# A change to a kernel

A Trainium2 kernel in raw Bass. Each change is traced through the code before it is run; then its result is given, and at the end why.

## The inputs

From the reference program:

~~~python
D_MODEL = 1024
BATCH = 1
SEQ = 1024
DEPTH = 2
CTX_LEN = 256
GRID_W = 64
HEAD_DIM = 64
GROUP_W = D_MODEL // 4
N_FOURIER_HEADS = GROUP_W // HEAD_DIM
N_Q_HEADS = GROUP_W // HEAD_DIM
N_KV_HEADS = 2
Q_PER_KV = N_Q_HEADS // N_KV_HEADS
KV_W = N_KV_HEADS * HEAD_DIM
WINDOW = 128
ATTN_BLOCK = 128
POOL_WINDOWS = (2, 4, 8, 16)
POOL_CH = GROUP_W // len(POOL_WINDOWS)
N_SGU_HEADS = 4
SGU_HEAD = GROUP_W // N_SGU_HEADS
SGU_CHUNK = 128
N_EXPERT_GROUPS = 4
EXPERTS_PER_GROUP = 8
N_EXPERTS = N_EXPERT_GROUPS * EXPERTS_PER_GROUP
TOP_K_FINE = 2
D_EXPERT = D_MODEL // 2
MOE_BLOCK = 128
ROPE_BASE = 10000.0
LN_EPS = 1e-6
NEG_INF = -1e30
RES_ALPHA = (2 * DEPTH) ** 0.25
INIT_BETA = (8 * DEPTH) ** -0.25
COL_FOURIER = 0
COL_Q = COL_FOURIER + GROUP_W
COL_K = COL_Q + N_Q_HEADS * HEAD_DIM
COL_V = COL_K + KV_W
COL_POOL = COL_V + KV_W
COL_U = COL_POOL + GROUP_W
COL_G = COL_U + GROUP_W
D_IN = COL_G + GROUP_W
kernel_name = 'hybrid_parallel_heads_flow_backbone'
def setup_inputs(seed: int = 0) -> dict:
    key = jax.random.key(seed)
    ks = jax.random.split(key, 24)
    f32 = jnp.float32
    L, D = DEPTH, D_MODEL
    def nrm(k, shape, fan_in, gain=1.0):
        return jax.random.normal(k, shape, f32) * (gain * fan_in ** -0.5)
    def std(k, shape, s=1.0):
        return jax.random.normal(k, shape, f32) * s
    return {
        'x': std(ks[0], (BATCH, SEQ, D)),
        'c': std(ks[1], (BATCH, D)),
        'ctx': std(ks[2], (BATCH, CTX_LEN, D)),
        'c_ctx': std(ks[3], (D,)),
        'w_ada': nrm(ks[4], (L, D, 6 * D), D, 0.5),
        'b_ada': std(ks[5], (L, 6 * D), 0.02),
        'w_in': nrm(ks[6], (L, D, D_IN), D),
        'w_fourier': nrm(ks[7], (L, GROUP_W, GROUP_W), GROUP_W),
        'attn_sink': std(ks[8], (L, N_Q_HEADS)),
        'w_pool': nrm(ks[9], (L, len(POOL_WINDOWS), POOL_CH, POOL_CH), POOL_CH),
        'pool_scale': 1.0 + std(ks[10], (L, GROUP_W), 0.1),
        'w_sgu': nrm(ks[11], (L, N_SGU_HEADS, SGU_CHUNK, SGU_CHUNK), SGU_CHUNK),
        'b_sgu': 1.0 + std(ks[12], (L, N_SGU_HEADS, SGU_CHUNK), 0.1),
        'w_out': nrm(ks[13], (L, D, D), D, INIT_BETA),
        'ln1_g': 1.0 + std(ks[14], (L, D), 0.1),
        'ln1_b': std(ks[15], (L, D), 0.02),
        'w_router_group': nrm(ks[16], (L, D, N_EXPERT_GROUPS), D),
        'w_router_expert': nrm(ks[17], (L, D, N_EXPERT_GROUPS, EXPERTS_PER_GROUP), D),
        'w_exp_gate': nrm(ks[18], (L, N_EXPERTS, D, D_EXPERT), D),
        'w_exp_up': nrm(ks[19], (L, N_EXPERTS, D, D_EXPERT), D),
        'w_exp_down': nrm(ks[20], (L, N_EXPERTS, D_EXPERT, D), D_EXPERT, INIT_BETA),
        'ln2_g': 1.0 + std(ks[21], (L, D), 0.1),
        'ln2_b': std(ks[22], (L, D), 0.02),
    }
def setup_inputs(seed=0):
    import zlib
    import numpy as np
    out = dict(_drawn_inputs(seed))
    spreads = {}
    factors = {'ctx': 8.0,
     'c_ctx': 4.513,
     'b_ada': 5.105,
     'attn_sink': 52.038,
     'pool_scale': 7.255,
     'b_sgu': 8.0}
    for name, (base, spread) in spreads.items():
        noise = np.random.default_rng([zlib.crc32(name.encode()), seed]).standard_normal(out[name].shape)
        drawn = base * np.exp(spread * noise) if base else spread * noise
        out[name] = jnp.asarray(drawn.astype(out[name].dtype))
    for name, factor in factors.items():
        out[name] = (out[name] * factor).astype(out[name].dtype)
    return out
~~~

## The kernel

This version passes the check below. Parts that the changes do not touch are left out, as marked.

~~~python
from contextlib import ExitStack
import numpy as np
import concourse.bass as bass
from concourse import mybir
F32 = mybir.dt.float32
I32 = mybir.dt.int32
BF16 = mybir.dt.bfloat16
ALU = mybir.AluOpType
ACT = mybir.ActivationFunctionType
AX = mybir.AxisListType.X
P = 128
HP = P // 2
D = 1024
KT = D // P
DEPTH = 2
SEQ, CTX = 1024, 256
LT, CT = SEQ // P, CTX // P
NT = LT + CT
HD = 64
NH, NKV = 4, 2
GW = D // 4
C_F, C_Q, C_K, C_V, C_P, C_U = 0, 256, 512, 640, 768, 1024
D_IN = 1536
DE = D // 2
JT = DE // P
# ... lines 26 to 33 stand in the diff
NEG = -1e30
PAD = 8
PL = PAD + SEQ + PAD
PW = PL + PAD + CTX + PAD
K_ID, K_TRI, K_ONE, K_ROT, K_CD, K_SD = (i * P for i in range(6))
# ... lines 39 to 42 left out
K_EW = K_GW + NG
K_IOTA = K_EW + EPG
# ... lines 45 to 47 left out
K_PART = K_NEG + 1
K_UPPER = K_PART + 1
K_N = K_UPPER + 1
def constant_tables():
# ... lines 52 to 67 left out
    before = np.where(r[None, :] >= r[:, None], 0, NEG)
    after = np.where(r[None, :] <= r[:, None], 0, NEG)
    masks = [(full, after), (before, after), (before, full)]
    k[:, K_MASK:K_EDGE] = np.concatenate([np.concatenate(m, 1) for m in masks], 1)
    for g, w in enumerate((2, 4, 8, 16)):
        p, t, n = slice(g % 2 * HD, g % 2 * HD + HD), g // 2, SEQ
        pos = np.concatenate([np.arange(8), np.arange(n - 8, n)])
        k[p, K_EDGE + 16 * t:K_EDGE + 16 * t + 16] = 1 / (np.minimum(pos + w // 2, n) - np.maximum(pos - w // 2, 0))
        k[p, K_IW + t] = 1 / w
    k[:, K_GW:K_GW + NG] = NG - np.arange(NG)
# ... lines 78 to 84 stand in the diff
    tok, freq = np.arange(SEQ), 10000.0 ** (-np.arange(16) / 16)
    rope = np.zeros((P, 2, SEQ))
    for m in range(P):
        place = (tok // HD if m % HD < 32 else tok % HD).astype(float)
# ... lines 89 to 99 left out
    ids = (np.arange(NT)[None, :] * P + r[:, None]).astype(np.int32)
    f = np.float32
    return k.astype(f), rope.astype(f), dft(SEQ).astype(f), dft(CTX)[:, :, :2 * P].astype(f).copy(), ids
class Steps:
    def __init__(self, sem):
        self.sem, self.n, self.base = sem, 0, 0
# ... lines 106 to 108 left out
    def at(self):
        return self.base + self.n
# ... lines 111 to 117 left out
def over(ap, n):
    return ap.unsqueeze(ap.ndim).to_broadcast(list(ap.shape) + [n])
def across(ap, n):
    return ap.unsqueeze(1).to_broadcast([ap.shape[0], n] + list(ap.shape[1:]))
# ... lines 122 to 131 left out
    def sem(name):
        taken.append(nc.alloc_semaphore(name + suffix))
        return taken[-1]
# ... lines 135 to 139 left out
        self.spare = sb(name + "_spare", [P, 1])
# ... lines 141 to 147 left out
def rows_stats(nc, v, s, src, r):
    nc.vector.memset(r.spare[:, :], 0.0)
    for j in range(src.shape[-1] // r.w):
        nc.vector.bn_stats(r.stats[:, j, :], src[:, j * r.w:(j + 1) * r.w]).then_inc(s.sem, s.up())
    v.wait_ge(s.sem, s.at())
# ... lines 153 to 178 left out
def project_first(nc, g, m):
    a, l = g.a, 0
    NC, PC, NW, LEAD = 6 * D // 512, 4, 5, 4
    HK = KT // PC
    CHUNKS = DEPTH * NC
    by_dve = lambda c: c >= LEAD and (c - LEAD) % 2 == 1
    with ExitStack() as ctx:
        sb = lambda n, s, dt=F32: ctx.enter_context(nc.sbuf_tensor(f"{n}_{l}", s, dt))
        sem = semaphores(nc, ctx, f"_proj{l}")
        psum = lambda n, s: ctx.enter_context(nc.psum_tensor(f"{n}_{l}", s, F32))
# ... lines 189 to 196 left out
        T = psum("turned", [P, KT, P])
        A, B, C, Dk = psum("bankA", [P, 512]), psum("bankB", [P, 512]), psum("bankC", [P, 4, P]), psum("bankD", [P, P])
        M = [psum(f"ada_ps{i}", [P, 512]) for i in range(2)]
# ... lines 200 to 454 left out
def project_again(nc, g, m, l):
    a = g.a
    with ExitStack() as ctx:
        sb = lambda n, s, dt=F32: ctx.enter_context(nc.sbuf_tensor(f"{n}_{l}", s, dt))
        sem = semaphores(nc, ctx, f"_proj{l}")
        psum = lambda n, s: ctx.enter_context(nc.psum_tensor(f"{n}_{l}", s, F32))
# ... lines 461 to 490 left out
                def step(t, q):
                    if not (t >= NT - 2):
                        sp.wait_ge(used, t + 1)
                        sp.wait_ge(turned, t + 1)
                        fetch(t + 2, q)
# ... lines 496 to 515 left out
                def step(t, q):
                    if not (t >= NT - 2):
                        norm_power(nc, pool, g, c_norm, t + 2)
                        norm_power(nc, pool, g, x_norm, t + 2)
                    if not kv_only(t):
                        norm_power(nc, pool, g, v_norm, t)
# ... lines 522 to 546 left out
                def step(t, q):
                    last = t == NT - 1
                    if not last:
                        modulate(t + 1, 1 - q)
                    if not (t >= NT - 2):
                        normalise(t + 2, q)
                    v.wait_ge(c_done, t + 1)
                    kdst = (m.kT, P) if not stream(t) else (m.kcT, -LT * P)
                    pdst = PAD if not stream(t) else PL + PAD - LT * P
                    if kv_only(t):
                        nc.vector.tensor_copy(m.kcT[:, at_tile(t, P, -LT * P)], C[:, 2, :]).then_inc(c_free, 1)
                    else:
                        nc.vector.tensor_copy(m.qT[:, :, at_tile(t)], C[:, 0:2, :])
                        nc.vector.tensor_copy(kdst[0][:, at_tile(t, P, kdst[1])], C[:, 2, :])
                        nc.vector.tensor_copy(m.pT[:, 0, at_tile(t, P, pdst)], C[:, 3, :]).then_inc(c_free, 1)
                        v.wait_ge(d_done, t + 1)
                        nc.vector.tensor_copy(m.pT[:, 1, at_tile(t, P, pdst)], Dk[:, :]).then_inc(d_free, 1)
                        v.wait_ge(a_free, t + 2)
                        sg = m.sg[:, t, :]
                        rows_norm(nc, v, s, sg, sg, v_norm, t).then_inc(s.sem, s.up())
# ... lines 567 to 583 left out
                def step(t, q):
                    if not kv_only(t):
                        act.wait_ge(a_done, t + 1)
                        nc.scalar.activation(m.u[:, :, at_tile(t)], A[:, 0:GW].rearrange("p (j n) -> p j n", j=2), ACT.Gelu)
                        nc.scalar.activation(m.sg[:, t, :], A[:, GW:2 * GW], ACT.Gelu).then_inc(a_free, 1)
                    act.wait_ge(b_done, t + 1)
                    vb = 1 if not stream(t) else 2
                    if not kv_only(t):
                        nc.scalar.activation(m.a[:, t, :], B[:, 0:GW], ACT.Copy)
                    nc.scalar.activation(m.v[:, t + vb, :], B[:, GW:GW + P], ACT.Copy).then_inc(b_free, 1)
                    if not (t == NT - 1):
                        modulate(t + 1, 1 - q)
                    if t + 2 < NT:
                        gating(t + 2, q)
# ... lines 598 to 614 left out
                def step(t, q):
                    pe.wait_ge(mod_a, t + 1)
                    pe.wait_ge(mod_v, t + 1)
                    h = hT[q]
                    if not kv_only(t):
                        pe.wait_ge(a_free, t + 1)
                        pe.wait_ge(ug_ld, 16)
                        for j in range(2):
                            run(A[:, j * P:(j + 1) * P], lambda k: w[:, k, C_U + j * P:C_U + (j + 1) * P], lambda k: h[:, k, :])
                        run(A[:, GW:2 * GW], lambda k: h[:, k, :], lambda k: w[:, k, C_U + GW:D_IN]).then_inc(a_done, 1)
                    pe.wait_ge(b_free, t + 1)
                    pe.wait_ge(w_ld, 32)
                    if not kv_only(t):
                        run(B[:, 0:GW], lambda k: h[:, k, :], lambda k: w[:, k, C_F:C_Q])
                    run(B[:, GW:GW + P], lambda k: h[:, k, :], lambda k: w[:, k, C_V:C_P]).then_inc(b_done, 1)
                    if not (t == NT - 1):
                        turn(t + 1, 1 - q)
                    pe.wait_ge(c_free, t + 1)
                    if not kv_only(t):
                        for j in range(2):
                            run(C[:, j, :], lambda k: w[:, k, C_Q + j * P:C_Q + (j + 1) * P], lambda k: h[:, k, :])
                    i = run(C[:, 2, :], lambda k: w[:, k, C_K:C_V], lambda k: h[:, k, :])
                    if not kv_only(t):
                        i = run(C[:, 3, :], lambda k: w[:, k, C_P:C_P + P], lambda k: h[:, k, :])
                    i.then_inc(c_done, 1)
                    if not kv_only(t):
                        pe.wait_ge(d_free, t + 1)
                        run(Dk[:, :], lambda k: w[:, k, C_P + P:C_U], lambda k: h[:, k, :]).then_inc(d_done, 1)
# ... lines 643 to 649 left out
        sb = lambda n, s, dt=F32: ctx.enter_context(nc.sbuf_tensor(f"{n}_{l}", s, dt))
        sem = semaphores(nc, ctx, f"_trans{l}")
# ... lines 652 to 844 left out
def attend(nc, g, m, l):
    a = g.a
    N = NT if l < DEPTH - 1 else LT
    BW = 3 * P
    KW = BW + CTX
    with ExitStack() as ctx:
        sb = lambda n, s, dt=F32: ctx.enter_context(nc.sbuf_tensor(f"{n}_{l}", s, dt))
        sem = semaphores(nc, ctx, f"_att{l}")
# ... lines 853 to 867 left out
        S = psum("scores", [P, 2, 512])
# ... lines 869 to 871 left out
        Y = psum("proj", [P, 2, 512])
# ... lines 873 to 890 left out
        turn_of, turns = {}, [0, 0]
# ... lines 892 to 901 left out
        with nc.Block() as block:
# ... lines 903 to 1150 left out
            def _(pe):
# ... lines 1152 to 1180 left out
                def values(t, pair):
# ... lines 1182 to 1187 left out
                    for j in js:
                        block = t + j if j < 3 else LT + 2 + j - 3
                        for kv in range(NKV):
                            mm = nc.tensor.matmul(O[kv * HD:(kv + 1) * HD, pair, :], m.v[:, block, kv * HD:(kv + 1) * HD], pT[pair][:, kv, j, :],
                                                  start=j == js[0], stop=j == 4)
                    mm.then_inc(pv_done, 1)
                def gate(t):
                    if t:
                        pe.wait_ge(o_ready, t)
                    for h in range(NH):
                        mm = nc.tensor.matmul(O[h % 2 * HD:(h % 2 + 1) * HD, 2 + h // 2, :], m.sg[:, t, h * HD:(h + 1) * HD], ws[:, h, :], start=True, stop=True)
                    mm.then_inc(gate_full, 1)
                def spread_den(t):
                    pe.wait_ge(diag_ready, t + 1)
                    for pair in range(2):
                        for kv in range(NKV):
                            mm = nc.tensor.matmul(O[kv * HD:(kv + 1) * HD, 2 + pair, :], g.k[:, K_ONE:K_ONE + HD], dg[:, 2 * kv + pair, :], start=True, stop=True)
                    mm.then_inc(rb_full, 1)
                def project_half(u, half):
                    if u:
                        pe.wait_ge(y_used, 2 * u - 1 + half)
# ... lines 1209 to 1211 left out
                    for j, (k, rows) in enumerate(mix):
# ... lines 1213 to 1216 left out
                        mm = nc.tensor.matmul(Y[:, half, :], rows, wo[:, k, half * 512:(half + 1) * 512], start=j == 0, stop=j == KT - 1)
                    mm.then_inc((y0_full, y1_full)[half], 1)
# ... lines 1219 to 1222 left out
                def router(u):
# ... lines 1224 to 1232 left out
                    for k in range(KT):
                        o = k % 2 * HD
                        mm = nc.tensor.matmul(T[b][o:o + NR, 0, :], wr[:, k, :], hT[:, k, :], start=k < 2, stop=k >= KT - 2)
                    mm.then_inc(r_full, 1)
# ... lines 1237 to 1270 left out
                router_rows(N - 1)
def route_and_experts(nc, g, l):
    a = g.a
# ... lines 1274 to 1280 stand in the diff
        sem = semaphores(nc, ctx, f"_moe{l}")
        psum = lambda n, s: ctx.enter_context(nc.psum_tensor(f"{n}_{l}", s, F32))
        G, E = g.logits[:, 0:N, 0:NG], g.logits[:, 0:N, NG:NR].rearrange("p t (g e) -> p t g e", g=NG)
# ... lines 1284 to 1286 left out
        top = [sb(f"fine_top{k}", [P, N]) for k in range(2)]
        tie, eoh = sb("fine_tie", [P, N]), [sb(f"fine_hot{k}", [P, N, EPG]) for k in range(2)]
# ... lines 1289 to 1321 stand in the diff
        wd = [sb(f"w_down{i}", [P, JT, D]) for i in range(2)]
        idx, dst = [sb(f"rows_idx{i}", [P, 1], I32) for i in range(2)], [sb(f"y_idx{i}", [P, 1], I32) for i in range(2)]
        xg = [sb(f"rows{i}", [P, D]) for i in range(2)]
        by = lambda x, n: x.rearrange("p (a b) -> p a b", b=n)
        xT = [by(room[0][:, 0:D], P), by(room[0][:, D:D + D // 2], HP)]
# ... lines 1327 to 1330 left out
        T = psum("rows_turned", [P, KT, P])
        H = [psum(f"gate_up{i}", [P, 4, P]) for i in range(2)]
# ... lines 1333 to 1341 stand in the diff
        g_in, u_in, d_in = ([sem(f"{n}_in{i}") for i in range(2)] for n in ("gate", "up", "down"))
        copied, rows_in, rows_clear = sem("idx_copied"), [sem(f"rows_in{i}") for i in range(2)], sem("rows_clear")
# ... lines 1344 to 1349 left out
        def each_turn(eng, body):
            eng.wait_ge(table_ready, 1)
            n = eng.value_load(tab[0:1, 4 * TC:4 * TC + 1], min_val=TURNS_MIN, max_val=TURNS_MAX)
# ... lines 1353 to 1355 left out
        with nc.Block() as block:
            @block.sync
            def _(sp):
                def weights(i):
                    for q in range(2):
# ... lines 1361 to 1368 left out
                        for o, (n, s) in enumerate((("w_exp_gate", g_in), ("w_exp_up", u_in))):
                            src = a[n][l][bass.ds(e, 1)].rearrange("a (p k) n -> p (a k) n", k=KT)
                            sp.dma_start(wgu[q][:, o, :, :], src, cond=new).then_inc(s[q], 16)
# ... lines 1372 to 1375 left out
                        src = a["w_exp_down"][l][bass.ds(e, 1)].rearrange("a (j p) n -> p (a j) n", p=P)
                        sp.dma_start(wd[q][:, :, :], src, cond=new).then_inc(d_in[q], 16)
                each_turn(sp, weights)
            @block.gpsimd
            def _(pool):
# ... lines 1381 to 1383 left out
                pool.wait_ge(slots_ready, 1)
# ... lines 1385 to 1387 left out
                def fetch(i, q):
                    rows = slice(0, P if q == 0 else HP)
                    nc.gpsimd.tensor_copy(idx[q][:, :], tok[:, q, bass.ds(i, 1)]).then_inc(s.sem, s.up())
                    pool.wait_ge(s.sem, s.at())
# ... lines 1392 to 1395 left out
                def store(i, q):
                    nc.gpsimd.tensor_copy(dst[q][:, :], name_i[:, q, bass.ds(i, 1)]).then_inc(s.sem, s.up())
                    pool.wait_ge(s.sem, s.at())
# ... lines 1399 to 1427 left out
            def _(v):
                s = Steps(v_step)
                step = lambda i: i.then_inc(s.sem, s.up())
                done = lambda: v.wait_ge(s.sem, s.at())
                tt, red, sts, ts = nc.vector.tensor_tensor, nc.vector.tensor_reduce, nc.vector.scalar_tensor_tensor, nc.vector.tensor_scalar
# ... lines 1433 to 1450 left out
                for k in range(2):
# ... lines 1452 to 1457 left out
                    step(red(tie[:, :], eoh[k][:, :, :], AX, ALU.max))
                    done()
                    step(tt(eoh[k][:, :, :], eoh[k][:, :, :], over(tie[:, :], EPG), ALU.is_equal))
                    done()
                    for j in range(NG):
                        step(tt(hot[k][:, :, j, :], over(goh[:, :, j], EPG), eoh[k][:, :, :], ALU.mult))
                    if k == 0:
                        step(sts(sel[:, :, :], eoh[0][:, :, :], -1e38, sel[:, :, :], ALU.mult, ALU.add))
                    done()
                chosen = [h[:, :, :, :].rearrange("p t g e -> p t (g e)") for h in hot]
                tt(both[:, :, :], chosen[0], chosen[1], ALU.add).then_inc(hot_ready, 1)
# ... lines 1469 to 1496 stand in the diff
                    sh, to = 1 << i, ends[i % 2]
                    step(nc.vector.tensor_copy(to[:, :, 0:sh], src[:, :, 0:sh]))
                    step(tt(to[:, :, sh:NE], src[:, :, sh:NE], src[:, :, 0:NE - sh], ALU.add))
                    done()
                    src = to
                step(tt(give[:, :], src[:, LONG, NE - 1:NE], src[:, SHORT, NE - 1:NE], ALU.subtract))
                done()
                step(ts(give_i[:, :], give[:, :], 0.0, 171.0, ALU.max, ALU.mult))
                done()
                step(ts(give_i[:, :], give_i[:, :], 9, None, ALU.arith_shift_right))
# ... lines 1507 to 1509 left out
                step(ts(moved[:, :], src[:, 2, :], give[:, 0:1], None, ALU.min))
                done()
                step(tt(ends_n[:, LONG, :], src[:, LONG, :], moved[:, :], ALU.subtract))
# ... lines 1513 to 1646 stand in the diff
                done()
                step(tt(gsum[:, :], gsum[:, :], esum[:, :], ALU.mult))
# ... lines 1649 to 1660 left out
                def products(i):
                    for j in range(JT):
                        v.wait_ge(silu_done, i * 4 + j + 1)
                        nc.vector.tensor_tensor(hid[:, j, :], silu[:, j % 2, :], H[j % 2][:, 1, :], ALU.mult).then_inc(hid_done, 1)
                    turn_copy(i, 1)
                    v.wait_ge(silu_s_done, i + 1)
                    nc.vector.tensor_tensor(hid_s[:, :], silu_s[:, :], Hs[:, 1, :], ALU.mult).then_inc(hid_s_done, 1)
# ... lines 1668 to 1671 left out
            def _(act):
# ... lines 1673 to 1676 left out
                def outputs(i):
                    for j in range(JT):
                        act.wait_ge(h_full, i * 4 + j + 5)
                        nc.scalar.activation(silu[:, j % 2, :], H[j % 2][:, 0, :], ACT.Silu).then_inc(silu_done, 1)
                    act.wait_ge(yo_free[0], i + 1)
                    for h in range(2):
                        act.wait_ge(y_full, i * 2 + h + 3)
                        nc.scalar.activation(yo[:, h * 512:(h + 1) * 512], Y[:, h, :], ACT.Copy).then_inc(y_done, 1)
                    act.wait_ge(hs_full, i + 2)
                    nc.scalar.activation(silu_s[:, :], Hs[:, 0, :], ACT.Silu).then_inc(silu_s_done, 1)
                    act.wait_ge(hid_s_turned, i + 1)
                    nc.scalar.activation(hidT_s[:, :, :], Ts[:, 0:2, :], ACT.Copy).then_inc(hidT_s_ready, 1)
                    act.wait_ge(yo_free[1], i + 1)
                    act.wait_ge(ys_full, i + 2)
                    nc.scalar.activation(yo_s[:, :], Y[:, 0, :], ACT.Copy).then_inc(ys_done, 1)
                each_turn(act, outputs)
            @block.tensor
            def _(pe):
                pe.nop().then_inc(h_full, 4)
                pe.nop().then_inc(hs_full, 1)
                pe.nop().then_inc(y_full, 2)
                pe.nop().then_inc(ys_full, 1)
# ... lines 1699 to 1707 stand in the diff
                mm.then_inc(turns_listed, 1)
                pe.wait_ge(slots_hot, 3)
# ... lines 1710 to 1720 stand in the diff
                    if ks[0] == 0:
                        pe.wait_ge(rows_in[q], i * 16 + 16)
                        if q:
                            take_wait(pe, taken)
                    rows = P if q == 0 else HP
                    for k in ks:
                        tr = nc.tensor.transpose(T[:, k, 0:rows], xg[q][0:rows, k::KT], g.k[0:rows, K_ID:K_ID + rows])
                    if ks[-1] == KT - 1:
                        tr.then_inc(turned[q], 1)
                def experts(i):
                    pe.wait_ge(xT_ready[0], i + 1)
                    pe.wait_ge(g_in[0], i * 16 + 16)
                    for j in range(JT):
                        pe.wait_ge(hid_done, i * 4 + j + 1)
                        for o in range(2):
                            if j == 0 and o == 1:
                                pe.wait_ge(u_in[0], i * 16 + 16)
                            for k in range(KT):
                                mm = nc.tensor.matmul(H[j % 2][:, o, :], wgu[0][:, o, k, j * P:(j + 1) * P], xT[0][:, k, :], start=k == 0, stop=k == KT - 1)
                        mm.then_inc(h_full, 1)
# ... lines 1741 to 1744 left out
                    for h in range(2):
                        pe.wait_ge(y_done, i * 2 + h + 1)
                        for j in range(JT):
                            mm = nc.tensor.matmul(Y[:, h, :], hid[:, j, :], wd[0][:, j, h * 512:(h + 1) * 512], start=j == 0, stop=j == JT - 1)
                        mm.then_inc(y_full, 1)
# ... lines 1750 to 1753 left out
                    for k in range(KT):
                        for c in range(2):
                            mm = nc.tensor.matmul(Hs[c * HP:(c + 1) * HP, :, :], xT[1][:, k, :], wgu[1][:, :, k, c * 2 * P:(c + 1) * 2 * P], start=k == 0, stop=k == KT - 1)
                    mm.then_inc(hs_full, 1)
# ... lines 1758 to 1766 left out
                    for j in range(JT):
                        for h in range(2):
                            mm = nc.tensor.matmul(Y[h * HP:(h + 1) * HP, 0, :], hidT_s[:, j % 2, j // 2 * HP:(j // 2 + 1) * HP], wd[1][:, j, h * 512:(h + 1) * 512],
                                                  start=j == 0, stop=j == JT - 1)
                    mm.then_inc(ys_full, 1)
                turn(0, 0, range(KT))
                each_turn(pe, experts)
def finish(nc, g):
    l = DEPTH - 1
    with ExitStack() as ctx:
        sb = lambda n, s, dt=F32: ctx.enter_context(nc.sbuf_tensor(f"{n}_end", s, dt))
        sem = semaphores(nc, ctx, "_end")
        psum = lambda n, s: ctx.enter_context(nc.psum_tensor(f"{n}_end", s, F32))
        ya, yb = sb("ya", [P, LT, D]), sb("yb", [P, LT, D])
        g2, ln2 = sb("g2", [P, D]), sb("ln2", [P, 2, D])
        diag = sb("gate_diag", [P, LT, 2, P])
        mv, rstd = sb("mean_var", [P, LT, 2]), sb("deviation", [P, LT])
        stats, spare = sb("norm_stats", [P, 2, 6]), sb("norm_spare", [P, 1])
        S = [psum(f"gated_sum{i}", [P, 2, 512]) for i in range(2)]
# ... lines 1786 to 1873 left out
        def sb(name, shape, dt=F32):
            return ctx.enter_context(nc.sbuf_tensor(name, shape, dt))
# ... lines 1876 to 1880 left out
        g.ids = sb("token_ids", [P, NT], I32)
# ... lines 1882 to 1934 left out
~~~

## The check

Each version is built for the chip and then run in the instruction-level simulator with its race detector on. The run must end, and the outputs must be finite and agree with the reference within bounds. A version can fail by a data race, a semaphore race, a deadlock, NaN or inf, wrong values, a read of memory that it has not written, or a refusal by the build. The simulator fills memory that was never written with NaN and refuses most reads of bytes that still belong to an earlier tile. The race detector takes semaphore waits and drains, with what follows from them, as order. Queue order serves between TensorE's matmuls and transposes, except in the row-tile case below; on another engine it does not order a compute instruction's write after an earlier compute instruction's read, whatever the distance. It also counts as data races, when nothing orders them, two engines on one PSUM bank and 32-partition quadrant, reads included; two matmuls from different row tiles of one tiling mode into one bank and quadrant; and two Pool instructions in which different Q7 cores both read or both write the same 16 partitions, the cores being counted from each operand's start partition. A wait on an engine's compute instruction covers its earlier compute instructions. Most reads of SBUF or PSUM bytes last written under another tensor's name are refused, padding included.

## Change 1, to the kernel above

~~~diff
--- before.py
+++ after.py
@@ -26,8 +26,8 @@
 NG, EPG = 4, 8
 NE = NG * EPG
 NR = NG + NE
-NTURNS = 44
-NOWHERE = float(1 << 20)
+NTURNS = 28
+NO_NAME = 4096.0
 SCALE = float(HD) ** -0.5
 ALPHA = float((2 * DEPTH) ** 0.25)
 EPS = 1e-6
@@ -78,7 +78,7 @@
     k[:, K_EW:K_EW + EPG] = EPG - np.arange(EPG)
     k[:, K_IOTA:K_IOTA + P] = r
     k[:, K_PART] = r
-    k[:, K_UPPER] = r // HP
+    k[:, K_UPPER] = 2 * NO_NAME + r // HP
     k[:, K_NH] = -0.5
     k[:, K_EPS] = EPS
     k[:, K_NEG] = -1
@@ -1274,7 +1274,7 @@
     N = NT if l < DEPTH - 1 else LT
     CB = N * P // P
     TURNS_MIN = N * P * 2 // (P + HP)
-    TURNS_MAX = max(N * P * 2 // (HP + 1), (N * P * 2 // P + NE + 1) // 2)
+    TURNS_MAX = NTURNS - 2
     TC = NTURNS
     with ExitStack() as ctx:
         sb = lambda n, s, dt=F32: ctx.enter_context(nc.sbuf_tensor(f"{n}_{l}", s, dt))
@@ -1289,33 +1289,30 @@
         ediff, eexp, esum = sb("fine_diff", [P, N]), sb("fine_exp", [P, N]), sb("fine_sum", [P, N])
         hot = [sb(f"expert_hot{k}", [P, N, NG, EPG]) for k in range(2)]
         both = sb("expert_both", [P, N, NE])
-        tot = sb("running_total", [P, N, NE])
-        counts = sb("expert_tokens", [P, 2, NE])
-        cmp_n, parts = sb("count_cmp", [P, 2, NE, CB]), sb("expert_parts", [P, 3, NE])
+        count_i = sb("expert_tokens", [P, 2, NE], I32)
+        parts = sb("expert_parts", [P, 3, NE])
         ends = [sb(f"part_end{i}", [P, 3, NE]) for i in range(2)]
-        whole, moved, ends_n = sb("no_short", [P, NE]), sb("longs_halved", [P, NE]), sb("part_end_new", [P, 2, NE])
+        moved, ends_n = sb("longs_halved", [P, NE]), sb("part_end_new", [P, 2, NE])
         give, give_i = sb("to_halve", [P, 1]), sb("to_halve_i", [P, 1], I32)
         begin = sb("part_start", [P, 2, NE])
         half, turns, cmp_t = sb("half_parts", [P, 1]), sb("turns", [P, 1]), sb("turn_cmp", [P, TC])
-        spare, gap = sb("spare_long", [P, 1]), sb("late_gap", [P, 1])
-        late, late_by, lift, limit = sb("late", [P, NE]), sb("late_by", [P, NE]), sb("short_lift", [P, NE]), sb("long_tokens", [P, NE])
-        line, diag, col = sb("lines", [P, 5, NE]), sb("line_diag", [NE, 5, NE]), sb("line_col", [NE, 5])
+        spare, gap, gap0 = sb("spare_long", [P, 1]), sb("late_gap", [P, 1]), sb("late_gap_base", [P, 1])
+        late, lift0, lift, limit = sb("late", [P, NE]), sb("short_lift_base", [P, NE]), sb("short_lift", [P, NE]), sb("long_tokens", [P, NE])
+        line, col = sb("lines", [P, 5, NE]), sb("line_col", [NE, 5])
         late_in, early, per_e = sb("late_in", [P, NE]), sb("early", [P, NE]), sb("turn_of_expert", [NE, 2, TC])
         tab_f, tab = sb("table_f", [1, 4 * TC + 1]), sb("table", [1, 4 * TC + 1], I32)
-        pre, val, short = sb("rank", [P, N, NE]), sb("place_all", [P, N, NE]), sb("is_short", [P, N, NE])
+        val, short = sb("place_all", [P, N, NE]), sb("is_short", [P, N, NE])
         ranks = sb("ranks", [P, 2, 2, N])
-        rank_i, rank_f = sb("rank_i", [P, 2, N], I32), sb("rank_f", [P, 2, N])
-        place_f, place_i = sb("place_f", [P, 2, N]), sb("place_i", [P, 2, N], I32)
+        rank_i, place_i = sb("rank_i", [P, 2, N], I32), sb("place_i", [P, 2, N], I32)
         bits_i, bits_f = [sb(f"place_{n}", [P, 2, N], I32) for n in ("turn", "row")], [sb(f"place_{n}_f", [P, 2, N]) for n in ("turn", "row")]
-        bits_s, second = sb("place_row_short", [P, 2, N]), sb("second_short", [P, 2, N])
+        bits_s, second, second_i = sb("place_row_short", [P, 2, N]), sb("second_short", [P, 2, N]), sb("second_short_i", [P, 2, N], I32)
         names, digit_i, digit = sb("slot_names", [P, N, 2], I32), sb("slot_digit_i", [P, 2, N, 2], I32), sb("slot_digit", [P, 2, N, 2])
         name_hot = sb("name_hot", [P, N, 2, 2, TC], BF16)
         long_hot, short_hot = sb("long_hot", [P, N, 2, P], BF16), sb("short_hot", [P, N, 2, HP], BF16)
         room = [sb(f"room{i}", [P, (20 - 4 * i) * P]) for i in range(2)]
         picked = [room[0][:, k * 2 * N * NE:(k + 1) * 2 * N * NE].rearrange("p (a t e) -> p a t e", a=2, t=N) for k in range(2)]
         turn_hot = room[1][:, 0:N * 2 * TC].rearrange("p (t k n) -> p t k n", t=N, k=2)
-        empty, low = sb("slot_empty", [P, 2, TC]), sb("slot_low", [P, 2, TC])
-        name_f, name_i, half_i = sb("slot_name_f", [P, 2, TC]), sb("slot_name", [P, 2, TC], I32), sb("slot_half", [P, 1])
+        low, name_f, tok_f, name_i = sb("slot_low", [P, 2, TC]), sb("slot_name_f", [P, TC]), sb("slot_token_i", [P, TC], I32), sb("slot_name", [P, 2, TC], I32)
         tok = sb("slot_token", [P, 2, TC], I32)
         waited, taken, rows_seen = sem("waited"), sem("taken"), sem("rows_seen")
         wgu = [sb(f"w_gate_up{i}", [P, 2, KT, DE]) for i in range(2)]
@@ -1333,9 +1330,11 @@
         Y = psum("down", [P, 2, 512])
         Hs, Ts = psum("gate_up_short", [P, 2, 2 * P]), psum("hid_turned", [P, 4, P])
         flat = lambda x: x[:, :, :].rearrange("p a b -> p (a b)")
-        before, total = flat(Hs)[:, 0:N * NE], flat(Ts)[:, 0:N * NE]
-        tab_ps, name_ps = H[1][0:1, :, 0:TC], flat(H[0])[:, 0:4 * TC].rearrange("p (j i t) -> p j i t", j=2, i=2)
+        before, total = flat(Hs)[:, 0:N * NE].rearrange("p (t e) -> p t e", t=N), flat(Ts)[:, 0:NE]
+        col_ps = flat(Ts)[0:NE, 2 * P:2 * P + 5]
+        tab_ps, name_ps = H[1][0:1, :, 0:TC], [b[:, 0:2 * TC].rearrange("p (i t) -> p i t", i=2) for b in (flat(H[0]), Y[:, 0, :])]
         v_step, exp_in, exp_out, hot_ready, counted, prefixed = sem("v_step"), sem("exp_in"), sem("exp_out"), sem("hot_ready"), sem("counted"), sem("prefixed")
+        lines_ready, lines_turned = sem("lines_ready"), sem("lines_turned")
         per_e_ready, turns_listed = sem("per_e_ready"), sem("turns_listed")
         table_ready, slots_hot, slots_summed, slots_ready = (
             sem(n) for n in ("table_ready", "slots_hot", "slots_summed", "slots_ready"))
@@ -1469,28 +1468,26 @@
                 step(tt(ediff[:, :], top[1][:, :], top[0][:, :], ALU.subtract))
                 done()
                 nc.vector.engine_nop().then_inc(exp_in, 1)
-                r = lambda x: x.rearrange("p (t e) -> p t e", t=N)
-                v.wait_ge(counted, 1)
-                step(nc.vector.tensor_copy(tot[:, :, :], r(total)))
-                done()
-                for t in range(1, N):
-                    step(tt(tot[:, t, :], tot[:, t, :], tot[:, t - 1, :], ALU.add))
-                    done()
-                step(nc.vector.tensor_copy(counts[:, 0, :], tot[:, N - 1, :]))
-                step(ts(counts[:, 1, :], tot[:, N - 1, :], -float(HP), None, ALU.add))
-                done()
-                for j in range(2):
-                    step(sts(cmp_n[:, j, :, :], across(g.k[:, K_IOTA:K_IOTA + CB], NE), float(P), over(counts[:, j, :], CB), ALU.mult, ALU.is_lt))
-                done()
-                step(red(parts[:, 0:2, :], cmp_n[:, :, :, :], AX, ALU.add))
-                done()
+                for k in range(2):
+                    step(ts(names[:, :, k], g.ids[:, 0:N], 2.0, float(k), ALU.mult, ALU.add))
+                done()
+                step(ts(digit_i[:, 0, :, :], names[:, :, :], 6, None, ALU.arith_shift_right))
+                step(ts(digit_i[:, 1, :, :], names[:, :, :], HP - 1, None, ALU.bitwise_and))
+                done()
+                step(ts(digit[:, 0, :, :], digit_i[:, 0, :, :], float(HP), -NO_NAME, ALU.mult, ALU.add))
+                step(nc.vector.tensor_copy(digit[:, 1, :, :], digit_i[:, 1, :, :]))
                 SHORT, LONG = 0, 1
                 step(nc.vector.memset(begin[:, :, 0:1], 0.0))
-                step(tt(parts[:, SHORT, :], parts[:, SHORT, :], parts[:, LONG, :], ALU.subtract))
-                done()
-                step(ts(whole[:, :], parts[:, SHORT, :], 0.0, None, ALU.is_equal))
-                done()
-                step(sts(parts[:, 2, :], parts[:, LONG, :], 1.0, whole[:, :], ALU.min, ALU.mult))
+                v.wait_ge(counted, 1)
+                step(ts(count_i[:, 0, :], total, float(P - 1), None, ALU.add))
+                step(ts(count_i[:, 1, :], total, float(HP - 1), None, ALU.add))
+                done()
+                step(ts(count_i[:, :, :], count_i[:, :, :], 7, None, ALU.arith_shift_right))
+                done()
+                step(tt(parts[:, SHORT, :], count_i[:, 0, :], count_i[:, 1, :], ALU.subtract))
+                step(nc.vector.tensor_copy(parts[:, LONG, :], count_i[:, 1, :]))
+                done()
+                step(sts(parts[:, 2, :], parts[:, LONG, :], 1.0, parts[:, SHORT, :], ALU.min, ALU.is_gt))
                 done()
                 src = parts
                 for i in range(5):
@@ -1513,134 +1510,125 @@
                 step(sts(ends_n[:, SHORT, :], moved[:, :], 2.0, src[:, SHORT, :], ALU.mult, ALU.add))
                 done()
                 src = ends_n
+                step(tt(half[:, :], src[:, SHORT, NE - 1:NE], src[:, LONG, NE - 1:NE], ALU.add))
                 step(nc.vector.tensor_copy(begin[:, :, 1:NE], src[:, :, 0:NE - 1]))
-                done()
+                step(ts(gap0[:, :], src[:, LONG, NE - 1:NE], 2.0 * P, -float(P), ALU.mult, ALU.add))
+                step(nc.vector.tensor_copy(line[:, 1, :], src[:, LONG, :]))
+                done()
+                step(sts(cmp_t[:, :], g.k[:, K_IOTA:K_IOTA + TC], 2.0, half[:, 0:1].to_broadcast([P, TC]), ALU.mult, ALU.is_lt))
                 step(tt(parts[:, 0:2, :], src[:, :, :], begin[:, :, :], ALU.subtract))
-                done()
-                step(tt(half[:, :], src[:, SHORT, NE - 1:NE], src[:, LONG, NE - 1:NE], ALU.add))
+                step(ts(lift0[:, :], begin[:, SHORT, :], 2.0 * P, float(P), ALU.mult, ALU.add))
+                done()
+                step(red(turns[:, :], cmp_t[:, :], AX, ALU.add))
                 step(ts(limit[:, :], parts[:, LONG, :], float(P), None, ALU.mult))
-                step(nc.vector.tensor_copy(line[:, 1, :], src[:, LONG, :]))
-                done()
-                step(ts(half[:, :], half[:, :], 0.5, None, ALU.mult))
+                step(sts(lift0[:, :], src[:, LONG, :], -2.0 * P, lift0[:, :], ALU.mult, ALU.add))
+                done()
+                step(tt(turns[:, :], turns[:, :], src[:, LONG, NE - 1:NE], ALU.max))
                 step(nc.vector.tensor_copy(line[:, 0, :], begin[:, LONG, :]))
-                step(ts(late_in[:, :], begin[:, SHORT, :], 1.0, None, ALU.add))
-                done()
-                step(tt(cmp_t[:, :], g.k[:, K_IOTA:K_IOTA + TC], half[:, 0:1].to_broadcast([P, TC]), ALU.is_lt))
-                done()
-                step(red(turns[:, :], cmp_t[:, :], AX, ALU.add))
-                done()
-                step(tt(turns[:, :], turns[:, :], src[:, LONG, NE - 1:NE], ALU.max))
-                done()
+                step(nc.vector.tensor_copy(line[:, 2, :], begin[:, SHORT, :]))
+                done()
+                step(sts(gap[:, :], turns[:, :], -2.0 * P, gap0[:, :], ALU.mult, ALU.add))
+                step(sts(late[:, :], begin[:, SHORT, :], turns[:, 0:1], parts[:, SHORT, :], ALU.is_ge, ALU.mult))
                 step(tt(spare[:, :], src[:, LONG, NE - 1:NE], turns[:, :], ALU.subtract))
-                step(tt(late[:, :], begin[:, SHORT, :], turns[:, 0:1].to_broadcast([P, NE]), ALU.is_ge))
-                done()
-                step(ts(gap[:, :], spare[:, :], 2.0 * P, -float(P), ALU.mult, ALU.add))
-                step(tt(late[:, :], late[:, :], parts[:, SHORT, :], ALU.mult))
-                step(tt(late_in[:, :], late_in[:, :], spare[:, 0:1].to_broadcast([P, NE]), ALU.add))
-                step(nc.vector.tensor_copy(line[:, 2, :], begin[:, SHORT, :]))
-                done()
-                step(tt(late_by[:, :], late[:, :], gap[:, 0:1].to_broadcast([P, NE]), ALU.mult))
-                step(tt(line[:, 3, :], late_in[:, :], late[:, :], ALU.mult))
+                done()
+                step(sts(lift[:, :], late[:, :], gap[:, 0:1], lift0[:, :], ALU.mult, ALU.add))
+                step(ts(late_in[:, :], begin[:, SHORT, :], spare[:, 0:1], 1.0, ALU.add, ALU.add))
                 step(tt(early[:, :], parts[:, SHORT, :], late[:, :], ALU.subtract))
                 done()
-                step(tt(line[:, 4, :], line[:, 2, :], early[:, :], ALU.add))
-                step(sts(lift[:, :], begin[:, SHORT, :], 2.0 * P, late_by[:, :], ALU.mult, ALU.add))
-                done()
-                step(sts(lift[:, :], src[:, LONG, :], -2.0 * P, lift[:, :], ALU.mult, ALU.add))
-                step(tt(diag[:, :, :], line[0:NE, :, :], across(g.k[0:NE, K_ID:K_ID + NE], 5), ALU.mult))
-                done()
-                step(ts(lift[:, :], lift[:, :], float(P), None, ALU.add))
-                step(red(col[:, :], diag[:, :, :], AX, ALU.add))
-                done()
+                tt(line[:, 3, :], late_in[:, :], late[:, :], ALU.mult).then_inc(lines_ready, 1)
+                tt(line[:, 4, :], begin[:, SHORT, :], early[:, :], ALU.add).then_inc(lines_ready, 1)
+                v.wait_ge(prefixed, 1)
+                step(tt(short[:, :, :], before, across(limit[:, :], N), ALU.is_ge))
+                step(sts(val[:, :, :], across(begin[:, LONG, :], N), 2.0 * P, before, ALU.mult, ALU.add))
+                done()
+                step(tt(short[:, :, :], short[:, :, :], across(lift[:, :], N), ALU.mult))
+                done()
+                step(tt(val[:, :, :], val[:, :, :], short[:, :, :], ALU.add))
+                for k in range(2):
+                    step(tt(picked[k][:, 0, :, :], chosen[k], before, ALU.mult))
+                done()
+                for k in range(2):
+                    step(tt(picked[k][:, 1, :, :], chosen[k], val[:, :, :], ALU.mult))
+                v.wait_ge(lines_turned, 1)
+                step(nc.vector.tensor_copy(col[:, :], col_ps))
+                done()
+                for k in range(2):
+                    step(red(ranks[:, k, :, :], picked[k][:, :, :, :], AX, ALU.add))
+                placed = s.at()
                 iota0, iota1 = (g.k[0:NE, K_IOTA + j:K_IOTA + j + TC] for j in range(2))
                 step(ts(per_e[:, 0, :], iota0, col[:, 0:1], None, ALU.is_ge))
                 step(ts(per_e[:, 1, :], iota0, col[:, 2:3], None, ALU.is_ge))
-                done()
+                listed = s.at()
+                v.wait_ge(s.sem, placed)
+                step(nc.vector.tensor_copy(rank_i[:, :, :], ranks[:, :, 0, :]))
+                step(tt(place_i[:, :, :], ranks[:, :, 0, :], ranks[:, :, 1, :], ALU.add))
+                placed = s.at()
+                v.wait_ge(s.sem, listed)
+                step(sts(per_e[:, 0, :], iota0, col[:, 1:2], per_e[:, 0, :], ALU.is_lt, ALU.mult))
+                listed = s.at()
                 sts(per_e[:, 1, :], iota0, col[:, 4:5], per_e[:, 1, :], ALU.is_lt, ALU.mult).then_inc(per_e_ready, 1)
-                step(sts(per_e[:, 0, :], iota0, col[:, 1:2], per_e[:, 0, :], ALU.is_lt, ALU.mult))
-                done()
+                v.wait_ge(s.sem, placed)
+                step(ts(rank_i[:, :, :], rank_i[:, :, :], P - 1, None, ALU.bitwise_and))
+                placed = s.at()
+                v.wait_ge(s.sem, listed)
                 sts(per_e[:, 0, :], iota1, col[:, 3:4], per_e[:, 0, :], ALU.is_equal, ALU.add).then_inc(per_e_ready, 1)
+                v.wait_ge(s.sem, placed)
+                step(tt(place_i[:, :, :], place_i[:, :, :], rank_i[:, :, :], ALU.subtract))
+                placed = s.at()
                 step(nc.vector.tensor_copy(tab_f[:, 4 * TC:4 * TC + 1], turns[0:1, :]))
+                v.wait_ge(s.sem, placed)
+                step(ts(bits_i[0][:, :, :], place_i[:, :, :], 8, None, ALU.arith_shift_right))
+                step(ts(bits_i[1][:, :, :], place_i[:, :, :], 2 * P - 1, None, ALU.bitwise_and))
+                done()
+                step(ts(second_i[:, :, :], bits_i[1][:, :, :], float(P + HP), None, ALU.is_ge))
+                step(ts(second[:, :, :], bits_i[1][:, :, :], float(P + HP), None, ALU.is_ge))
+                step(ts(bits_s[:, :, :], bits_i[1][:, :, :], -float(P), None, ALU.add))
+                step(nc.vector.tensor_copy(bits_f[1][:, :, :], bits_i[1][:, :, :]))
+                done()
+                step(tt(bits_f[0][:, :, :], bits_i[0][:, :, :], second_i[:, :, :], ALU.add))
+                step(sts(bits_s[:, :, :], second[:, :, :], -float(HP), bits_s[:, :, :], ALU.mult, ALU.add))
+                placed = s.at()
                 v.wait_ge(turns_listed, 1)
                 t_of = tab_f[:, 0:2 * TC].rearrange("p (q t) -> p q t", q=2)
                 f_of = tab_f[:, 2 * TC:4 * TC].rearrange("p (q t) -> p q t", q=2)
                 step(nc.vector.tensor_copy(t_of, tab_ps[:, 0:2, :]))
-                done()
                 step(nc.vector.tensor_copy(f_of[:, :, 0:1], tab_ps[:, 2:4, 0:1]))
-                step(tt(f_of[:, :, 1:TC], t_of[:, :, 1:TC], t_of[:, :, 0:TC - 1], ALU.not_equal))
-                done()
-                step(tt(f_of[:, :, 1:TC], f_of[:, :, 1:TC], tab_ps[:, 2:4, 1:TC], ALU.mult))
-                done()
-                nc.vector.tensor_copy(tab[:, :], tab_f[:, :]).then_inc(table_ready, 1)
-                v.wait_ge(prefixed, 1)
-                step(nc.vector.tensor_copy(pre[:, 0, :], r(before)[:, 0, :]))
-                step(tt(pre[:, 1:N, :], r(before)[:, 1:N, :], tot[:, 0:N - 1, :], ALU.add))
-                done()
-                step(tt(short[:, :, :], pre[:, :, :], across(limit[:, :], N), ALU.is_ge))
-                step(sts(val[:, :, :], across(begin[:, LONG, :], N), 2.0 * P, pre[:, :, :], ALU.mult, ALU.add))
-                done()
-                step(tt(short[:, :, :], short[:, :, :], across(lift[:, :], N), ALU.mult))
-                done()
-                step(tt(val[:, :, :], val[:, :, :], short[:, :, :], ALU.add))
-                done()
-                for k in range(2):
-                    step(tt(picked[k][:, 0, :, :], chosen[k], pre[:, :, :], ALU.mult))
-                    step(tt(picked[k][:, 1, :, :], chosen[k], val[:, :, :], ALU.mult))
-                done()
-                for k in range(2):
-                    step(red(ranks[:, k, :, :], picked[k][:, :, :, :], AX, ALU.add))
-                done()
-                step(nc.vector.tensor_copy(rank_i[:, :, :], ranks[:, :, 0, :]))
-                step(tt(place_f[:, :, :], ranks[:, :, 0, :], ranks[:, :, 1, :], ALU.add))
-                done()
-                step(ts(rank_i[:, :, :], rank_i[:, :, :], P - 1, None, ALU.bitwise_and))
-                done()
-                step(nc.vector.tensor_copy(rank_f[:, :, :], rank_i[:, :, :]))
-                done()
-                step(tt(place_f[:, :, :], place_f[:, :, :], rank_f[:, :, :], ALU.subtract))
-                done()
-                step(nc.vector.tensor_copy(place_i[:, :, :], place_f[:, :, :]))
-                done()
-                step(ts(bits_i[0][:, :, :], place_i[:, :, :], 8, None, ALU.arith_shift_right))
-                step(ts(bits_i[1][:, :, :], place_i[:, :, :], 2 * P - 1, None, ALU.bitwise_and))
-                for k in range(2):
-                    step(ts(names[:, :, k], g.ids[:, 0:N], 2.0, k + 1.0, ALU.mult, ALU.add))
-                done()
-                step(ts(digit_i[:, 0, :, :], names[:, :, :], 6, None, ALU.arith_shift_right))
-                step(ts(digit_i[:, 1, :, :], names[:, :, :], HP - 1, None, ALU.bitwise_and))
-                done()
-                step(nc.vector.tensor_copy(digit[:, :, :, :], digit_i[:, :, :, :]))
-                for i in range(2):
-                    step(nc.vector.tensor_copy(bits_f[i][:, :, :], bits_i[i][:, :, :]))
-                step(ts(bits_s[:, :, :], bits_i[1][:, :, :], -float(P), None, ALU.add))
-                step(ts(second[:, :, :], bits_i[1][:, :, :], float(P + HP), None, ALU.is_ge))
-                done()
-                step(tt(bits_f[0][:, :, :], bits_f[0][:, :, :], second[:, :, :], ALU.add))
-                step(sts(bits_s[:, :, :], second[:, :, :], -float(HP), bits_s[:, :, :], ALU.mult, ALU.add))
-                done()
+                listed = s.at()
+                v.wait_ge(s.sem, placed)
                 wide = lambda x, n: over(x[:, :, :].rearrange("p k t -> p t k"), n)
                 iota = lambda c, n: g.k[:, c:c + n].unsqueeze(1).unsqueeze(1).to_broadcast([P, N, 2, n])
                 step(tt(turn_hot[:, :, :, :], iota(K_IOTA, TC), wide(bits_f[0], TC), ALU.is_equal))
+                placed = s.at()
+                v.wait_ge(s.sem, listed)
+                step(tt(f_of[:, :, 1:TC], t_of[:, :, 1:TC], t_of[:, :, 0:TC - 1], ALU.not_equal))
+                listed = s.at()
                 tt(short_hot[:, :, :, :], iota(K_IOTA, HP), wide(bits_s, HP), ALU.is_equal).then_inc(slots_hot, 1)
-                done()
+                v.wait_ge(s.sem, listed)
+                step(tt(f_of[:, :, 1:TC], f_of[:, :, 1:TC], tab_ps[:, 2:4, 1:TC], ALU.mult))
+                listed = s.at()
+                v.wait_ge(s.sem, placed)
                 for i in range(2):
                     tt(name_hot[:, :, :, i, :], turn_hot[:, :, :, :], over(digit[:, i, :, :], TC), ALU.mult).then_inc(slots_hot, 1)
-                tt(long_hot[:, :, :, :], iota(K_IOTA, P), wide(bits_f[1], P), ALU.is_equal).then_inc(slots_hot, 1)
+                v.wait_ge(s.sem, listed)
+                nc.vector.tensor_copy(tab[:, :], tab_f[:, :]).then_inc(table_ready, 1)
+                for h in range(2):
+                    t = slice(h * (N // 2), (h + 1) * (N // 2))
+                    tt(long_hot[:, t, :, :], iota(K_IOTA, P)[:, t, :, :], wide(bits_f[1], P)[:, t, :, :], ALU.is_equal).then_inc(slots_hot, 1)
                 v.wait_ge(slots_summed, 1)
-                step(nc.vector.tensor_copy(low[:, :, :], name_ps[:, :, 1, :]))
-                done()
-                step(sts(name_f[:, :, :], name_ps[:, :, 0, :], float(HP), low[:, :, :], ALU.mult, ALU.add))
-                done()
-                step(ts(empty[:, :, :], name_f[:, :, :], 0.0, NOWHERE, ALU.is_equal, ALU.mult))
-                done()
-                step(sts(name_f[:, :, :], name_f[:, :, :], -1.0, empty[:, :, :], ALU.add, ALU.add))
-                done()
-                step(nc.vector.tensor_copy(name_i[:, :, :], name_f[:, :, :]))
-                done()
-                step(ts(tok[:, :, :], name_i[:, :, :], 1, None, ALU.arith_shift_right))
-                step(sts(name_f[:, 1, :], name_f[:, 1, :], 2.0, g.k[:, K_UPPER:K_UPPER + 1].to_broadcast([P, TC]), ALU.mult, ALU.add))
-                done()
-                nc.vector.tensor_copy(name_i[:, 1, :], name_f[:, 1, :]).then_inc(slots_ready, 1)
+                step(nc.vector.tensor_copy(low[:, 1, :], name_ps[1][:, 1, :]))
+                done()
+                step(tt(name_f[:, :], name_ps[1][:, 0, :], low[:, 1, :], ALU.add))
+                done()
+                step(ts(tok_f[:, :], name_f[:, :], NO_NAME, None, ALU.add))
+                step(sts(name_i[:, 1, :], name_f[:, :], 2.0, g.k[:, K_UPPER:K_UPPER + 1].to_broadcast([P, TC]), ALU.mult, ALU.add))
+                done()
+                step(ts(tok[:, 1, :], tok_f[:, :], 1, None, ALU.arith_shift_right))
+                v.wait_ge(slots_summed, 2)
+                step(nc.vector.tensor_copy(low[:, 0, :], name_ps[0][:, 1, :]))
+                done()
+                step(sts(name_i[:, 0, :], name_ps[0][:, 0, :], NO_NAME, low[:, 0, :], ALU.add, ALU.add))
+                done()
+                ts(tok[:, 0, :], name_i[:, 0, :], 1, None, ALU.arith_shift_right).then_inc(slots_ready, 1)
                 v.wait_ge(exp_out, 2)
                 step(red(gsum[:, :], gexp[:, :, :], AX, ALU.add))
                 step(ts(esum[:, :], eexp[:, :], 1.0, None, ALU.add))
@@ -1699,9 +1687,18 @@
                 pe.nop().then_inc(y_done, 2)
                 pe.nop().then_inc(ys_done, 1)
                 pe.wait_ge(hot_ready, 1)
-                m = both[:, :, :].rearrange("p t e -> p (t e)")
-                nc.tensor.matmul(total, g.k[:, K_ONE:K_ONE + P], m, start=True, stop=True).then_inc(counted, 1)
-                nc.tensor.matmul(before, g.k[:, K_TRI:K_TRI + P], m, start=True, stop=True).then_inc(prefixed, 1)
+                ones = g.k[:, K_ONE:K_ONE + P]
+                for t in range(N):
+                    mm = nc.tensor.matmul(total, ones, both[:, t, :], start=t == 0, stop=t == N - 1)
+                mm.then_inc(counted, 1)
+                nc.tensor.matmul(before, g.k[:, K_TRI:K_TRI + P], both[:, :, :], start=True, stop=False)
+                for u in range(N - 1):
+                    mm = nc.tensor.matmul(before[:, u + 1:N, :], ones, across(both[:, u, :], N - 1 - u), start=False, stop=u == N - 2)
+                mm.then_inc(prefixed, 1)
+                pe.wait_ge(lines_ready, 2)
+                for j in range(5):
+                    mm = nc.tensor.matmul(col_ps[:, j:j + 1], line[:, j, :], g.k[:, K_ID:K_ID + 1], start=True, stop=True)
+                mm.then_inc(lines_turned, 1)
                 pe.wait_ge(per_e_ready, 2)
                 for j, c in enumerate((K_PART, K_ONE)):
                     mm = nc.tensor.matmul(tab_ps[:, 2 * j:2 * j + 2, :], g.k[0:NE, c:c + 1], per_e[:, :, :], start=True, stop=True)
@@ -1710,11 +1707,13 @@
                 both_k = [(t, k) for t in range(N) for k in range(2)]
                 for n, (t, k) in enumerate(both_k):
                     for h in range(2):
-                        mm = nc.tensor.matmul(name_ps[h * HP:(h + 1) * HP, 1, :, :], short_hot[:, t, k, :], name_hot[:, t, k, :, :],
+                        mm = nc.tensor.matmul(name_ps[1][h * HP:(h + 1) * HP, :, :], short_hot[:, t, k, :], name_hot[:, t, k, :, :],
                                               start=n == 0, stop=n == 2 * N - 1)
-                pe.wait_ge(slots_hot, 4)
+                mm.then_inc(slots_summed, 1)
                 for n, (t, k) in enumerate(both_k):
-                    mm = nc.tensor.matmul(name_ps[:, 0, :, :], long_hot[:, t, k, :], name_hot[:, t, k, :, :], start=n == 0, stop=n == 2 * N - 1)
+                    if n % N == 0:
+                        pe.wait_ge(slots_hot, 4 + n // N)
+                    mm = nc.tensor.matmul(name_ps[0], long_hot[:, t, k, :], name_hot[:, t, k, :, :], start=n == 0, stop=n == 2 * N - 1)
                 mm.then_inc(slots_summed, 1)
                 pe.wait_ge(slots_ready, 1)
                 def turn(i, q, ks):
~~~

### Trace

1. Hunks in order.
- Constants: `NTURNS` 44→28, `NOWHERE` becomes `NO_NAME = 4096.0`, and table column `K_UPPER` gains 2·4096.
- `TURNS_MAX = NTURNS - 2` = 26.
- Buffers: `tot`, `counts`, `cmp_n`, `whole`, `late_by`, `diag`, `pre`, `rank_f`, `place_f`, `empty`, `half_i` go. `count_i`, `gap0`, `lift0`, `second_i`, `tok_f` arrive; `name_f` becomes [P, TC].
- PSUM: `before` is [P,N,32] in `Hs`; `total` is `Ts` columns 0-31; `col_ps` is `Ts` columns 256-260 on partitions 0-31; `name_ps` is split over `H[0]` and `Y[:, 0, :]`. New semaphores are `lines_ready` and `lines_turned`.
- Vector: names move to the front, counts use integers, fewer waits, and `placed`/`listed` waits interleave two chains.
- PE: totals and prefixes accumulate in PSUM, five column matmuls are added, and short names are summed before long ones.

2. Counts. `total` accumulates over t=0..N-1 with `start=t == 0`, so each partition holds c per expert. The new long count is (c+63)>>7; the old one counted i with 128i < c-64, which is ceil((c-64)/128). c=64 gives 0 both ways, c=65 gives 1, c=193 gives 2. Shorts are (c+127)>>7 minus that: c=129 gives 2-1=1. `parts[2]` is min(L,1) > S, which is 1 only for L≥1 and S=0 because S is 0 or 1. This equals the old product. `done()` separates the add, the in-place shift and the conversion.

3. Turn bound. With N=10, the sum of ceil(c/128) over 32 experts is at most (2560+32·127)/128, so 51 parts, and half rounded up is 26. Longs reach at most (2560+32·63)/128=35. Halving roughly a third of the surplus, as `171 >> 9` gives, takes all-long 35 to 24; 32 longs become 22. Both are within 26. N=8 is smaller. Does the table hold a prefetch? Index turns+1 is at most 27, inside TC=28. How far `fetch` runs ahead stands in omitted lines, but the mean load is 80 slots per expert, so turns should stay well under 26.

4. Prefix. The first matmul writes all N·32=320 columns of `Hs` with `start=True`, setting the bits. Then u=0 adds the ones product of `both[:, 0]` to tiles 1..9 (288 columns), u=4 to tiles 5..9, u=8 to tile 9 alone. Tile t therefore receives all u<t, which is the old `before + tot[t-1]`. No other start touches that bank in between. Could `stop` only on the last, partial region matter? The Trainium skill's PSUM page says `last_mm` behaves like 0, so the sums stand. The counts are small integers, and 320 columns fit one bank.

5. The `Ts` bank: PE writes `total`, vector reads it after `counted`, and PE writes `col_ps` only after `pe.wait_ge(lines_ready, 2)`, whose increments follow vector waits covering both reads of `total`. Meanwhile vector reads `before` in `Hs`, a different bank. Each of the five matmuls has `start=True` in one quadrant; that clears bits but leaves the data of finished columns. Output j is line[0, j, e], picked by identity column 0. All 128 partitions of rows 0-4 are written, so no NaN enters. Rows 0-2 were completed by earlier `done()` calls; rows 3-4 carry the increments.

6. Line algebra. gap = 2P·endL - P - 2P·turns equals the old spare·2P - P. lift = late·gap + 2P·begin + P - 2P·endL, unchanged. `late_in` = begin + spare + 1. `cmp_t` tests 2·iota < half, with `half` now undivided. Every read follows a `done()` after its writer: `lift0` is written, waited on, updated, waited on, then read. `begin[:, :, 0:1]` comes from the early memset.

7. Picks. `picked[k][:, 0]` uses `before` while `val` is being updated; `done()` stands before `picked[k][:, 1]` reads `val`. Both are complete at the `done()` after the `col` copy, before the reductions. Each two-input operation has only one PSUM input. `picked` covers 1280 of 2560 columns, and `turn_hot` 560 of 2048.

8. Interleaved waits, by hand. Let the ranks finish at count a: `placed`=a, and the two per_e steps give `listed`=a+2. Waiting a permits `rank_i` and `place_i`, so `placed`=a+4. Waiting a+2 permits both in-place per_e updates; the first gives `listed`=a+5 and the second raises `per_e_ready`. Waiting a+4 permits the mask (a+6). Waiting a+5 permits the final add to `per_e[:, 0]`. Waiting a+6 permits `place_i - rank_i` (a+7), then the tab_f copy is a+8, and waiting a+7 permits the bit splits. All increments come from one in-order engine, so each value has one meaning. The integer results are 256q+m as before.

9. Second stretch. `turn_hot` waits for the `bits_f[0]` and `bits_s` updates. `f_of` not_equal waits for the `t_of` copy, and its multiply waits for not_equal. `name_hot` waits for `turn_hot`. The `tab` copy waits for the multiply, which also covers the turns column. `tab_ps` is read in `H[1]`, and PE writes `Y` or `H[0]`, which are other banks, only after `pe.wait_ge(slots_hot, 3)`, whose last two increments follow those reads.

10. `slots_hot`: short 1, names 2 and 3, long halves 4 and 5. PE waits 3 for shorts. At n=0 it waits 4; at n=N (t=5 for N=10, t=4 for N=8) it waits 5, matching the slice boundary N//2. The short matmuls start once per 64-partition half, in separate quadrants. `slots_summed` 1 releases the vector read of `Y` while PE writes `H[0]`; 2 releases `H[0]`. Expert use of both follows `slots_ready`.

11. Names. The digit (n>>6)·64 - 4096 for n ≤ 2559 runs from -4096 to -1600 in multiples of 64: at most 64 units, exact in bf16. Adding 4096 back restores the name, and an empty slot gives 4096 with token 2048. The short name is 2(x-4096)+8192+h = 2x+h; empty gives 8192+h. Valid limits are 1279, 2559 and 5119, so empties stay outside. The bounds arguments stand in omitted lines. `tok_f` is I32, so the shift is legal. Neither `tok` nor `name_i` has an unwritten half at `slots_ready`.

12. Can the new waits cycle? PE order is counted, prefixed, lines_ready, lines_turned, per_e_ready, turns_listed, slots_hot, slots_summed. Vector follows it without asking for a later signal first. `turn_hot` in `room[1]` is read by operations without a step, but the `slots_hot` wait on PE and then `slots_summed` on vector order any later reuse. The early read of `g.ids` lost only PE waits in front of it; its load wait is unseen. SBUF shrinks: the big `tot`, `pre` and `cmp_n` are gone.

13. Weighing: no fault found. The riskiest new access is `col_ps` in the bank of `total`, closed by `pe.wait_ge(lines_ready, 2)`. Remaining doubt lies in the omitted bounds checks, the prefetch depth and the partial `stop`. The forecast is a pass.

Verdict before the run: it passes the check (chance of passing: 82 in 100).

### Result

The version passed the check. It also gave the right result on a Trainium2 chip.

## Why change 1 passed

A near version failed with a data race:

~~~text
PsumBankConflict: PSUM bank conflict (core 0): PE WRITE(gate_up0_0) and the earlier DVE READ(gate_up0_0) both use PSUM bank 2, partitions 0-31, and nothing orders them: the earlier instruction is DVE instruction #1093 and engine PE is only synchronized with DVE instructions through #1091.
Prior Instruction I-6409 : DVE TensorCopy wait:S[slots_summed_moe0]>=1 out=[dt.float32@slot_low_0_set+28:[[56, 128], [1, 28]]] in=[dt.float32@gate_up0_0_set+84:[[512, 128], [1, 28]]]  update:S[v_step_moe0]++1
[cut]
~~~

From that version to this one:

~~~diff
--- before.py
+++ after.py
@@ -1333,5 +1333,5 @@
         before, total = flat(Hs)[:, 0:N * NE].rearrange("p (t e) -> p t e", t=N), flat(Ts)[:, 0:NE]
         col_ps = flat(Ts)[0:NE, 2 * P:2 * P + 5]
-        tab_ps, name_ps = H[1][0:1, :, 0:TC], flat(H[0])[:, 0:4 * TC].rearrange("p (j i t) -> p j i t", j=2, i=2)
+        tab_ps, name_ps = H[1][0:1, :, 0:TC], [b[:, 0:2 * TC].rearrange("p (i t) -> p i t", i=2) for b in (flat(H[0]), Y[:, 0, :])]
         v_step, exp_in, exp_out, hot_ready, counted, prefixed = sem("v_step"), sem("exp_in"), sem("exp_out"), sem("hot_ready"), sem("counted"), sem("prefixed")
         lines_ready, lines_turned = sem("lines_ready"), sem("lines_turned")
@@ -1616,16 +1616,18 @@
                     tt(long_hot[:, t, :, :], iota(K_IOTA, P)[:, t, :, :], wide(bits_f[1], P)[:, t, :, :], ALU.is_equal).then_inc(slots_hot, 1)
                 v.wait_ge(slots_summed, 1)
-                step(nc.vector.tensor_copy(low[:, 1, :], name_ps[:, 1, 1, :]))
-                v.wait_ge(slots_summed, 2)
-                step(nc.vector.tensor_copy(low[:, 0, :], name_ps[:, 0, 1, :]))
-                done()
-                step(sts(name_i[:, 0, :], name_ps[:, 0, 0, :], NO_NAME, low[:, 0, :], ALU.add, ALU.add))
-                step(tt(name_f[:, :], name_ps[:, 1, 0, :], low[:, 1, :], ALU.add))
-                done()
-                step(ts(tok[:, 0, :], name_i[:, 0, :], 1, None, ALU.arith_shift_right))
+                step(nc.vector.tensor_copy(low[:, 1, :], name_ps[1][:, 1, :]))
+                done()
+                step(tt(name_f[:, :], name_ps[1][:, 0, :], low[:, 1, :], ALU.add))
+                done()
                 step(ts(tok_f[:, :], name_f[:, :], NO_NAME, None, ALU.add))
                 step(sts(name_i[:, 1, :], name_f[:, :], 2.0, g.k[:, K_UPPER:K_UPPER + 1].to_broadcast([P, TC]), ALU.mult, ALU.add))
                 done()
-                ts(tok[:, 1, :], tok_f[:, :], 1, None, ALU.arith_shift_right).then_inc(slots_ready, 1)
+                step(ts(tok[:, 1, :], tok_f[:, :], 1, None, ALU.arith_shift_right))
+                v.wait_ge(slots_summed, 2)
+                step(nc.vector.tensor_copy(low[:, 0, :], name_ps[0][:, 1, :]))
+                done()
+                step(sts(name_i[:, 0, :], name_ps[0][:, 0, :], NO_NAME, low[:, 0, :], ALU.add, ALU.add))
+                done()
+                ts(tok[:, 0, :], name_i[:, 0, :], 1, None, ALU.arith_shift_right).then_inc(slots_ready, 1)
                 v.wait_ge(exp_out, 2)
                 step(red(gsum[:, :], gexp[:, :, :], AX, ALU.add))
@@ -1706,5 +1708,5 @@
                 for n, (t, k) in enumerate(both_k):
                     for h in range(2):
-                        mm = nc.tensor.matmul(name_ps[h * HP:(h + 1) * HP, 1, :, :], short_hot[:, t, k, :], name_hot[:, t, k, :, :],
+                        mm = nc.tensor.matmul(name_ps[1][h * HP:(h + 1) * HP, :, :], short_hot[:, t, k, :], name_hot[:, t, k, :, :],
                                               start=n == 0, stop=n == 2 * N - 1)
                 mm.then_inc(slots_summed, 1)
@@ -1712,5 +1714,5 @@
                     if n % N == 0:
                         pe.wait_ge(slots_hot, 4 + n // N)
-                    mm = nc.tensor.matmul(name_ps[:, 0, :, :], long_hot[:, t, k, :], name_hot[:, t, k, :, :], start=n == 0, stop=n == 2 * N - 1)
+                    mm = nc.tensor.matmul(name_ps[0], long_hot[:, t, k, :], name_hot[:, t, k, :, :], start=n == 0, stop=n == 2 * N - 1)
                 mm.then_inc(slots_summed, 1)
                 pe.wait_ge(slots_ready, 1)
~~~

The easiest place to break is the overlap of short and long name sums. PE raises `slots_summed` after the short sums and goes straight on to the long ones, while the vector engine, past `v.wait_ge(slots_summed, 1)`, copies `name_ps[1][:, 1, :]`. What keeps this legal is the new `name_ps`, built `for b in (flat(H[0]), Y[:, 0, :])`: shorts accumulate in `Y`, longs in `H[0]`, which are different banks. `H[0]` is read only after `v.wait_ge(slots_summed, 2)`, and PE passes `pe.wait_ge(slots_ready, 1)` before expert work.

The near version kept both sums in `flat(H[0])[:, 0:4 * TC]`. Its message names the vector TensorCopy that waits for `slots_summed` at 1 and reads `gate_up0_0` at element 84. That is 2·28 + 28, exactly `name_ps[:, 1, 1, :]`. The PE write in bank 2 is one of the long matmuls into `name_ps[:, 0, :, :]`: between raising `slots_summed` for the short sums and passing `pe.wait_ge(slots_ready, 1)`, PE writes nothing else in `gate_up0_0`. They touch other columns, but the conflict rule goes by bank and 32-partition quadrant; the message, the stated check and the Trainium skill's PSUM page agree on that. PE knew vector instructions only through #1091, and the read was #1093.

The trace in hindsight. The forecast was right. Step 10 decided it: it puts the vector read in `Y` while PE writes `H[0]`, and holds the `H[0]` read for a count of 2. No step that bears on the result was found false, but step 3 has a gap: its 51 parts are counted before halving, and each halved long adds one part (`moved` leaves the longs and twice `moved` joins the shorts), so that count alone does not bound the turns. Step 13 ranks `col_ps` as the riskiest access, whereas the near run failed at the `name_ps` overlap; the order it cites for `col_ps` does hold. The prefetch depth and expected turns in step 3, the bounds arguments in step 11 and the load wait for `g.ids` in step 12 rested on left-out lines or an estimate. The pass settles them for the checked inputs, along with the partial `stop`. Other inputs were not run.

To carry over. When a semaphore is raised earlier so that a vector read of one PSUM result overlaps matmuls still producing another, check that the two results lie in different banks or quadrants; disjoint columns of one bank are not enough.
